# A change to a kernel

A Trainium2 kernel in Tile. Each change is traced through the code before it is run; then its result is given, and at the end why.

## The inputs

From the reference program:

~~~python
D_MODEL = 1024
BATCH = 1
SEQ = 512
DEPTH = 1
CTX_LEN = 256
GRID_W = 64
W_BRANCH = D_MODEL
N_BRANCH = 3
LRU_BLOCKS = 8
LRU_BW = W_BRANCH // LRU_BLOCKS
LRU_C = 8.0
CONV_W = 4
DIFF_HEAD_DIM = 64
DIFF_V_DIM = 2 * DIFF_HEAD_DIM
DIFF_HEADS = W_BRANCH // DIFF_V_DIM
SGU_GROUPS = 8
CHUNK = 128
Q_BLOCK = 128
ROPE_BASE = 10000.0
LN_EPS = 1e-5
RMS_EPS = 1e-5
D_IN = 9 * W_BRANCH + N_BRANCH * D_MODEL
SPLIT_POINTS = tuple(W_BRANCH * i for i in range(1, 10))
f32 = jnp.float32
kernel_name = "hybrid_rglru_diffattn_sgu_diffusion_block"
_first_inputs = setup_inputs
_narrow_inputs = setup_inputs
~~~

The reference program's inputs, by name, type and shape:

~~~text
x: float32 [1, 512, 1024]
c: float32 [1, 1024]
ctx: float32 [1, 256, 1024]
c_ctx: float32 [1024]
w_ada: float32 [1, 1024, 3072]
b_ada: float32 [1, 3072]
w_in: float32 [1, 1024, 12288]
b_in: float32 [1, 12288]
conv_w: float32 [1, 4, 1024]
conv_b: float32 [1, 1024]
lru_wa: float32 [1, 2, 8, 128, 128]
lru_ba: float32 [1, 2, 1024]
lru_wx: float32 [1, 2, 8, 128, 128]
lru_bx: float32 [1, 2, 1024]
lru_lambda: float32 [1, 2, 1024]
diff_lambda: float32 [1, 4, 64]
diff_norm_g: float32 [1, 128]
sgu_ln_g: float32 [1, 1024]
sgu_ln_b: float32 [1, 1024]
sgu_w: float32 [1, 8, 128, 128]
sgu_b: float32 [1, 8, 128]
w_branch: float32 [1, 3, 1024, 1024]
w_out: float32 [1, 1024, 1024]
ln_g: float32 [1, 1024]
ln_b: float32 [1, 1024]
~~~

## The kernel

This version passes the check below. Parts that the changes do not touch are left out, as marked.

~~~python
from contextlib import ExitStack
import numpy as np
import concourse.bass as bass
import concourse.tile as tile
from concourse import mybir
from concourse.masks import make_identity
from concourse._compat import with_exitstack
F32 = mybir.dt.float32
F32R = mybir.dt.float32r
AF = mybir.ActivationFunctionType
ALU = mybir.AluOpType
PSUM = bass.MemoryType.PSUM
P = 128
D = 1024
KT = 8
T = 512
TC = 256
TA = T + TC
H = 8
CW = 256
ALPHA = 2.0 ** 0.25
EPS = 1e-5
@with_exitstack
def block_kernel(ctx, tc, x, c, cctx_in, c_ctx, w_ada, b_ada, w_in, b_in, conv_w, conv_b,
# ... lines 25 to 28 left out
    V, S, G, PE = nc.vector, nc.scalar, nc.gpsimd, nc.tensor
    def f(ap):
        return ap.bitcast(F32)
    ctx.enter_context(tc.manual_schedule(engines={nc.tensor.engine}))
    cp = ctx.enter_context(tc.tile_pool(name="cp", bufs=1))
    gp = ctx.enter_context(tc.tile_pool(name="gp", bufs=1))
    wp = ctx.enter_context(tc.tile_pool(name="wp", bufs=2))
    acc = ctx.enter_context(tc.tile_pool(name="acc", bufs=2, space=PSUM))
    big = ctx.enter_context(tc.tile_pool(name="big", bufs=3, space=PSUM))
    def acc_t(name):
        return acc.tile([P, 512], F32, tag="acc", name=name)
    def big_t(name):
        return big.tile([P, 1024], F32, tag="big", name=name)
    def split(dst_h, dst_l, src):
        S.copy(dst_h, src)
        V.tensor_tensor(dst_l, src, f(dst_h), ALU.subtract)
    def mm3(ps, A, B, asl, bsl, first=True, last=True):
        n = len(asl)
        for i in range(n):
            ah, al = A[0][asl[i]], A[1][asl[i]]
            bh, bl = B[0][bsl[i]], B[1][bsl[i]]
            PE.matmul(ps, ah, bh, start=(first and i == 0), stop=False)
            PE.matmul(ps, ah, bl, start=False, stop=False)
            PE.matmul(ps, al, bh, start=False, stop=(last and i == n - 1))
    def proj_cm(ps, W, X, n0, n1, ks=range(KT)):
        mm3(ps, W, X, [np.s_[:, k, :] for k in ks], [np.s_[:, k, n0:n1] for k in ks],
            0 in ks, KT - 1 in ks)
    def proj_th(ps, X, tt, W, half):
        mm3(ps, X, W, [np.s_[:, 4 * half + k, tt * P:(tt + 1) * P] for k in range(4)],
            [np.s_[:, k, :] for k in range(4)], half == 0, half == 1)
    def proj_tm(ps, X, tt, W, ks=range(KT)):
        mm3(ps, X, W, [np.s_[:, k, tt * P:(tt + 1) * P] for k in ks],
            [np.s_[:, k, :] for k in ks], 0 in ks, KT - 1 in ks)
    reqs, pieces, raws, parts, last = [], [], {}, {}, {}
    state = {"dma": 0, "conv": 0, "use": 0, "lo": G, "keep": None, "slot": 0}
    def want(kind, src, c0, slots=None):
        i, n = len(reqs), 1 if kind == "cm" else 2
        if slots is None:
            slots = [(state["slot"] + j) % 4 for j in range(n)]
        state["slot"] = slots[-1] + 1
        reqs.append((kind, src, c0, slots, [last.get(sl) for sl in slots]))
        for sl in slots:
            last[sl] = i
        pieces.extend([(i, 0)] if kind == "cm" else [(i, 0), (i, 1)])
    def retired(i):
        return i is None or (i < state["use"] - 1 and i != state["keep"])
    def w_dma():
        if state["dma"] >= len(pieces):
# ... lines 77 to 79 left out
        if kind == "cm":
            raw = wp.tile([P, KT, P], F32, tag="raw", bufs=3, name=f"raw{i}")
            nc.sync.dma_start(raw, src[:, c0:c0 + P].rearrange("(k p) c -> p k c", p=P))
        elif kind != "tm":
            raw = wp.tile([P, 2, 512], F32, tag="raw", bufs=3, name=f"raw{i}_{part}")
# ... lines 85 to 87 left out
        else:
            raw = wp.tile([P, KT // 2, CW], F32, tag="raw", bufs=3, name=f"raw{i}_{part}")
# ... lines 90 to 93 left out
    def w_conv(ahead=True):
        j = state["conv"]
        i, part = pieces[j]
        kind, slots = reqs[i][0], reqs[i][3]
        if kind == "cm":
            t = wp.tile([P, 2, KT, P], F32R, tag=f"w{slots[0]}", bufs=1, name=f"w{i}")
            parts[i] = (t[:, 0], t[:, 1])
            h, l = parts[i]
        else:
            if part == 0:
                dims = [P, KT, CW] if kind == "tm" else [P, 4, 512]
                parts[i] = tuple(wp.tile(dims, F32R, tag=f"w{sl}", bufs=1, name=f"w{i}{n}")
# ... lines 106 to 108 left out
        state["hi"] = S.copy(h, raws[j])
        state["lo"].tensor_tensor(l, raws[j], f(h), ALU.subtract)
        state["conv"] += 1
        if ahead:
            w_dma()
    def pump(n=1):
        for _ in range(n):
            if state["conv"] >= len(pieces):
                return
            i, part = pieces[state["conv"]]
            if part == 0 and not all(retired(x) for x in reqs[i][4]):
                return
            w_conv()
    def w_next():
        i = state["use"]
        state["use"] += 1
        while state["conv"] < len(pieces) and pieces[state["conv"]][0] <= i:
            w_conv()
        return parts[i]
    win = w_in[0]
    def want_k(h, slots=None):
        want("cm", win, 3 * D + h * P, slots)
    def want_q(h, slots=None):
        want("cm", win, 2 * D + h * P, slots)
    def want_v(p, slots=None):
        want("tm", win, 4 * D + p * CW, slots)
    def want_gb(h, slots=None):
        want("cm", win, 5 * D + h * P, slots)
    fill = {-1: ([("gb", 0, 0)], []), 0: ([("gb", 1, 0)], []), 1: ([("gb", 2, 0)], [])}
    for p in range(3):
        i, ha_, hb_ = 8 * p, 2 * p + 2, 2 * p + 3
        fill[i + 2] = ([("qk", ha_, 0)], [])
        fill[i + 3] = ([("qk", ha_, 1)], [("v", p, 5)] if p else [])
        fill[i + 4] = ([("qk", ha_, 2)], [])
        fill[i + 5] = ([("v", p + 1, 0)], [("v", p + 1, 1)])
        fill[i + 6] = ([("qk", hb_, 0)], [])
        fill[i + 7] = ([("qk", hb_, 1)], [("v", p + 1, 2)])
        fill[i + 8] = ([("qk", hb_, 2)], [])
        fill[i + 9] = ([("v", p + 1, 3)], [("v", p + 1, 4)])
    for i, j in ((26, 3), (27, 4), (29, 5), (30, 6), (31, 7)):
        fill[i] = ([("gb", j, 0)], [])
    fill[28] = ([("v", 3, 5)], [("gb", 5, 1)])
    plan = []
    for i in sorted(fill):
        for kind, j, n in fill[i][0] + fill[i][1]:
            if n == 0:
                plan.append((kind, j, i))
    for h in range(2):
        want_k(h)
        want_q(h)
    want_v(0)
    turns = iter((2, 3, 0, 1, 2) + (3, 2) * 5 + (3, 2, 3, 0, 1))
    for kind, i, _ in plan:
        if kind == "v":
            want_v(i, (0, 1))
        elif kind == "gb":
            want_gb(i, (next(turns),))
        else:
            want_k(i, (next(turns),))
            want_q(i, (next(turns),))
    want("cm", win, 0)
    for i in range(9):
        if i < 7:
            want("cm", win, (i + 1) * P)
        if i > 1:
            want("cm", win, D + (i - 2) * P)
        if i == 0:
            want("cm", win, 10 * D)
        if i > 0:
            want("cm", w_branch[0, 1], (i - 1) * P)
        if 0 < i < 8:
            want("cm", win, 10 * D + i * P)
    want("cm", win, D + 7 * P)
    def want_th(src, c0):
        for n in range(2):
            want(f"t{n}", src, c0, (2 * n, 2 * n + 1))
    for j in range(2):
        want_th(win, 7 * D + j * 512)
    for g in range(8):
        want("cm", win, 9 * D + g * P)
        want("cm", w_branch[0, 0], g * P)
    for j in range(2):
        want_th(win, 6 * D + j * 512)
    for g in range(8):
        want("cm", win, 8 * D + g * P)
    for g in range(8):
        want("cm", win, 11 * D + g * P)
    for g in range(8):
        want("cm", w_branch[0, 2], g * P)
    want_th(w_out[0], 0)
    for j in range(2, 4):
        want("tm", w_out[0], j * CW)
    ident = cp.tile([P, P], F32, name="ident")
    make_identity(nc, ident)
    ones = cp.tile([P, P], F32, name="ones")
    V.memset(ones, 1.0 / P)
    epst = cp.tile([P, 1], F32, name="epst")
    V.memset(epst, EPS)
    tiny = cp.tile([P, 1], F32, name="tiny")
    V.memset(tiny, 2.0 ** -100)
    halfc = cp.tile([P, 1], F32, name="halfc")
    V.memset(halfc, 0.5)
    hb = cp.tile([P, 8], F32, name="hb")
    vbg = cp.tile([P, 8], F32, name="vbg")
    sc16 = cp.tile([P, 16], F32, name="sc16")
    colB = cp.tile([P, P], F32, name="colB")
    colC = cp.tile([P, P], F32, name="colC")
    gcol = cp.tile([P, 1], F32, name="gcol")
    nlam = cp.tile([P, 1], F32, name="nlam")
    lam1 = cp.tile([P, 1], F32, name="lam1")
    vbias = cp.tile([P, 8], F32, name="vbias")
    n8sp = cp.tile([P, 16], F32, name="n8sp")
    p8sp = cp.tile([P, 16], F32, name="p8sp")
    xh = gp.tile([P, 2, KT, T], F32R, tag="x", name="xhl")
    X = (xh[:, 0], xh[:, 1])
    chl = gp.tile([P, 2, KT, TC], F32R, tag="c", name="chl")
    C = (chl[:, 0], chl[:, 1])
    def bcol(t):
        return colC[:, t:t + 1]
    pre = {}
    with tc.tile_pool(name="hd", bufs=1) as hd:
        colA = hd.tile([P, P], F32, name="colA")
        mods = hd.tile([P, 4, KT], F32, name="mods")
        xtok = hd.tile([P, 4, D], F32, name="xtok")
        ctok = hd.tile([P, 2, D], F32, name="ctok")
        rowA = hd.tile([P, P], F32, name="rowA")
        V.memset(rowA, 0.0)
        nc.sync.dma_start(rowA[0:8, :], c[0].rearrange("(k p) -> k p", p=P))
        nc.sync.dma_start(rowA[8:16, :], c_ctx.rearrange("(k p) -> k p", p=P))
        nc.sync.dma_start(rowA[16:40, :], b_ada[0].rearrange("(k p) -> k p", p=P))
        w32 = hd.tile([P, KT, 32], F32, name="w32")
        V.memset(w32, 0.0)
        rowB = hd.tile([P, P], F32, name="rowB")
        rowC = hd.tile([P, P], F32, name="rowC")
        V.memset(rowB, 0.0)
        V.memset(rowC, 0.0)
        dl = hd.tile([P, 4, 64], F32, name="dl")
        adaw = {}
        def load_ada(r):
            for c0 in (256 * r, 1024 + 256 * r):
                adaw[c0] = hd.tile([P, KT, 256], F32, tag="ada", bufs=6, name=f"ada{c0}")
            n = KT // 2 if r == 0 else KT
            for k0 in range(0, KT, n):
                for c0 in (256 * r, 1024 + 256 * r):
                    nc.sync.dma_start(adaw[c0][:, k0:k0 + n],
                                      w_ada[0][k0 * P:(k0 + n) * P, c0:c0 + 256]
                                      .rearrange("(k p) c -> p k c", p=P))
        def load_x(r):
            cs = slice(256 * r, 256 * r + 256)
            nc.sync.dma_start(xtok[:, :, cs], x[0].rearrange("(t p) d -> p t d", p=P)[:, :, cs])
        def load_c(r):
            cs = slice(256 * r, 256 * r + 256)
            nc.sync.dma_start(ctok[:, :, cs],
                              cctx_in[0].rearrange("(t p) d -> p t d", p=P)[:, :, cs])
# ... lines 263 to 272 left out
        load_ada(1)
        w_conv(False)
        load_c(1)
        load_x(2)
# ... lines 277 to 280 left out
        load_c(3)
        tb = big_t("tcolA")
        PE.transpose(tb[:, 0:P], rowA, ident)
        V.tensor_copy(colA, tb[:, 0:P])
        sg = hd.tile([P, 16], F32, name="sg16")
# ... lines 286 to 290 left out
        def ada_mm(r):
            ps = acc_t(f"ada{r}")
            for k in range(KT):
                for j in range(4):
                    c0 = 256 * r + (1024 if j >= 2 else 0)
                    PE.matmul(ps[32 * j:32 * j + 32, 0:P], w32[:, k, :],
                              adaw[c0][:, k, (j % 2) * P:(j % 2) * P + P],
                              start=(k == 0), stop=(k == KT - 1), tile_position=(0, 32 * j))
            sb = hd.tile([P, P], F32, tag="adas", bufs=2, name=f"adas{r}")
            V.tensor_copy(sb, ps[:, 0:P])
            adas[r] = sb
        def ada_cols(r):
            tp = acc_t(f"adat{r}")
            PE.transpose(tp[:, 0:P], adas[r], ident)
            tv = tp[:, 0:P].rearrange("p (t j i) -> p t j i", t=2, j=2)
            for i in range(2):
                for sc in range(2):
                    o = 16 + 8 * sc + 2 * r
                    V.scalar_tensor_tensor(mods[:, 2 * i + sc, 2 * r:2 * r + 2], tv[:, sc, :, i],
                                           float(sc), colA[:, o:o + 2], op0=ALU.add, op1=ALU.add)
        def to_cm(r, i):
            tok, n = ((xtok, T), (ctok, TC))[i]
            tps = [big_t(f"x{i}_0")] if r == 0 else [acc_t(f"x{i}_{r}{j}") for j in range(2 - i)]
            pss = []
            for j in range(2):
                k = 2 * r + j
                ps = tps[j][:, 0:n] if len(tps) == 2 else tps[0][:, j * n:j * n + n]
                for tt in range(n // P):
                    PE.transpose(ps[:, tt * P:(tt + 1) * P], tok[:, tt, k * P:(k + 1) * P], ident)
                pss.append(ps)
            return pss
        def modulate(r, i, pss):
            dst, n = ((xh, T), (chl, TC))[i]
            for j in range(2):
                k = 2 * r + j
                xm = hd.tile([P, n], F32, tag=f"xm{i}", bufs=2, name=f"xm{i}_{k}")
                V.tensor_scalar(xm, pss[j], mods[:, 2 * i + 1, k:k + 1], mods[:, 2 * i, k:k + 1],
                                op0=ALU.mult, op1=ALU.add)
                S.copy(dst[:, 0, k, :], xm)
                (V if i == 0 else G).tensor_tensor(dst[:, 1, k, :], xm, f(dst[:, 0, k, :]),
                                                   ALU.subtract)
        x0 = to_cm(0, 0)
        ada_mm(0)
# ... lines 334 to 347 left out
        state["use"] = 4
        bks = [big_t(f"pre{i}") for i in range(3)]
        for h in range(2):
            pre["k", h], pre["q", h] = bks[h][:, 0:512], bks[h][:, 512:1024]
            pre["kc", h] = bks[2][:, 512 * h:512 * h + TC]
        def more(name, r):
            j, h = int(name[-1] == "1") * 2 + int(name[0] == "q"), int(name[-1])
            ks = range(2 * r, 2 * r + 2)
            if name[:2] == "kc":
                proj_cm(pre["kc", h], parts[j], C, 0, TC, ks)
            else:
                proj_cm(pre[name[0], h], parts[j], X, 0, T, ks)
# ... lines 360 to 387 left out
        state["lo"] = G
        tb = acc_t("tcolB")
        PE.transpose(tb[:, 0:P], rowC, ident)
        PE.transpose(tb[:, P:2 * P], rowB, ident)
        V.tensor_copy(colC, tb[:, 0:P])
        V.tensor_copy(colB, tb[:, P:2 * P])
        pr = hd.tile([P, 2, 64], F32, name="pr")
        V.tensor_tensor(pr, dl[:, 0:4:2, :], dl[:, 1:4:2, :], ALU.mult)
        l2 = hd.tile([P, 2], F32, name="l2")
        V.tensor_reduce(l2, pr, mybir.AxisListType.X, ALU.add)
        e2 = hd.tile([P, 2], F32, name="e2")
        S.activation(e2, l2, AF.Exp)
        V.scalar_tensor_tensor(nlam, e2[:, 1:2], -(0.8 - 0.6), e2[:, 0:1], op0=ALU.add,
                               op1=ALU.subtract)
        V.tensor_scalar(lam1, nlam, 1.0, None, op0=ALU.add)
        V.tensor_scalar(vbias, colC[:, 32:40], lam1, None, op0=ALU.mult)
        V.tensor_scalar(hb, colC[:, 40:48], 0.5, None, op0=ALU.mult)
        V.tensor_scalar(gcol, colB[:, 104:105], 1.0 - (0.8 - 0.6), None, op0=ALU.mult)
        V.tensor_scalar(vbg, vbias, gcol, None, op0=ALU.mult)
    sp16 = {n: cp.tile([P, 16], F32, name="sp" + n) for n in ("ab", "mx", "y", "z2")}
    def softplus():
        lam = colB[:, 72:88]
        ab, mx, y, z2 = (sp16[n] for n in ("ab", "mx", "y", "z2"))
        z, q = p8sp, n8sp
        ops = [lambda: V.tensor_scalar(ab, lam, -1.0, None, op0=ALU.mult),
               lambda: V.tensor_scalar(mx, ab, 0.0, None, op0=ALU.max),
               lambda: V.tensor_tensor(ab, ab, lam, ALU.max),
               lambda: S.activation(y, ab, AF.Exp, scale=-1.0),
               lambda: V.tensor_scalar(z, y, 2.0, None, op0=ALU.add),
               lambda: V.reciprocal(z, z),
               lambda: V.tensor_tensor(z, z, y, ALU.mult),
               lambda: V.tensor_tensor(z2, z, z, ALU.mult),
               lambda: V.memset(q, 2.0 / 19)]
        for n in range(17, 0, -2):
            ops.append(lambda: V.tensor_tensor(q, q, z2, ALU.mult))
            ops.append(lambda n=n: V.tensor_scalar(q, q, 2.0 / n, None, op0=ALU.add))
        ops += [lambda: V.tensor_tensor(q, q, z, ALU.mult),
                lambda: V.tensor_tensor(q, q, mx, ALU.add),
                lambda: V.tensor_scalar(p8sp, q, 8.0, None, op0=ALU.mult),
                lambda: V.tensor_scalar(n8sp, q, -8.0, None, op0=ALU.mult)]
        for fn in ops:
            chore(0.08, "softplus", fn)
    ob = gp.tile([P, H, T], F32, tag="h", name="ob")
    shmask = [(i + 16) % 32 for i in range(32)]
    mp = tc.alloc_tile_pool(name="mp", bufs=1, side="right", reuse_waits="tile")
    a1 = tc.alloc_tile_pool(name="a1", bufs=1, side="right", reuse_waits="tile")
    at = tc.alloc_tile_pool(name="at", bufs=1, reuse_waits="tile")
    msb = mp.tile([P, 2, T], F32, tag="msb", name="msb")
    ropc = a1.tile([P, T], F32, name="ropc")
    rops = a1.tile([P, T], F32, name="rops")
# ... lines 438 to 441 left out
    def chore(cost, tag, fn, after=-1):
        chores.append((cost, tag, fn, after))
    turn = [None, -1]
    def drain(budget):
        while chores and budget > 0:
            tags, held = [], []
            for _, t, _, after in chores:
                if after > turn[1]:
                    held.append(t)
                elif t not in tags and t not in held:
                    tags.append(t)
            if not tags:
                return
            tag = tags[1] if len(tags) > 1 and turn[0] == tags[0] else tags[0]
            j = next(j for j, ch in enumerate(chores) if ch[1] == tag)
            cost, turn[0], fn, _ = chores.pop(j)
            budget -= cost
            fn()
    def drain_tag(tag):
        while any(ch[1] == tag for ch in chores):
            drain(0.01)
    zq = []
    def z_evac(ps, b, name):
        if name in ("k1", "q1"):
            z = ob[:, 6 + (name == "q1"), :]
            S.activation(z, ps, AF.Identity, bias=b)
            return z
        if len(zq) >= 2:
            drain_tag(zq.pop(0))
        z = a1.tile([P, T], F32, tag="z", bufs=2, name="z" + name)
        S.activation(z, ps, AF.Identity, bias=b)
        zq.append(name)
        return z
    def rope(z, name):
        t = {}
        def c0():
            t[0] = a1.tile([P, T], F32, tag="t1", bufs=2, name="t1" + name)
            V.stream_shuffle(t[0], z, shmask)
            V.tensor_tensor(z, z, ropc, ALU.mult)
        chore(1.3, name, c0)
        chore(0.6, name, lambda: V.tensor_tensor(t[0], t[0], rops, ALU.mult))
        chore(0.6, name, lambda: V.tensor_tensor(z, z, t[0], ALU.add),
              -1 if turn[1] < 0 else turn[1] + 1)
    def q_evac(h, ps):
# ... lines 486 to 488 left out
        def hi():
            qds[h] = at.tile([P, 2, T], F32R, tag="qd", bufs=2, name="qd" + n)
            S.mul(qds[h][:, 0, :], z, 0.125)
        def lo():
            qd = qds[h]
            V.scalar_tensor_tensor(qd[:, 1, :], z, 0.125, f(qd[:, 0, :]),
                                   op0=ALU.mult, op1=ALU.subtract)
        chore(0.1, n, hi, 4 * h - 5)
        chore(0.7, n, lo)
    def k_split(n, h, z, sl):
        def hi():
            if h not in kds:
                kds[h] = at.tile([P, 2, TA], F32R, tag="kd", bufs=2, name=f"kd{h}")
            S.copy(kds[h][:, 0, sl], z)
        def lo():
            kd = kds[h]
            V.tensor_tensor(kd[:, 1, sl], z, f(kd[:, 0, sl]), ALU.subtract)
        w = (sl.stop - sl.start) / 960
        chore(0.1, n, hi, 4 * h - 5)
        chore(w + 0.15, n, lo)
    def k_evac(h, ps):
        n = f"k{h}"
        z = z_evac(ps, bcol(24 + h), n)
        rope(z, n)
        k_split(n, h, z, slice(0, T))
    def kc_evac(h, ps):
        drain_tag(f"c{h - 1}")
        zc = a1.tile([P, TC], F32, tag="zc", bufs=1, name=f"zc{h}")
        S.activation(zc, ps, AF.Identity, bias=bcol(24 + h))
        k_split(f"c{h}", h, zc, slice(T, TA))
    def v_alloc(p, hs=(0, 1)):
        for h in (2 * p + i for i in hs):
            vhl[h] = (at.tile([P, 6, P], F32R, tag="vh", bufs=3, name=f"vh{h}"),
                      at.tile([P, 6, P], F32R, tag="vl", bufs=3, name=f"vl{h}"))
    def v_evac(p, tt, ps, hs=(0, 1)):
        for hh in hs:
            vh, vl = vhl[2 * p + hh]
            split(vh[:, tt, :], vl[:, tt, :], ps[:, hh * P:(hh + 1) * P])
    later = []
    def v_group(p, W, tt):
        if p == 0 and 2 <= tt < 5:
            ps = big_t(f"v{p}_{tt}")
        else:
            ps = acc_t(f"v{p}_{tt}")
        if tt < 4:
            proj_tm(ps[:, 0:CW], X, tt, W)
        else:
            proj_tm(ps[:, 0:CW], C, tt - 4, W)
        pump()
        if p > 0 and tt == 0:
            v_evac(p, tt, ps, (0,))
            later.append(lambda: (v_alloc(p, (1,)), v_evac(p, tt, ps, (1,))))
        else:
            v_evac(p, tt, ps)
    def ob_gate(h):
        G.tensor_tensor(ob[:, h, :], ob[:, h, :], sbs[h], ALU.mult)
    done = set()
    def units(kind, i):
        W = {}
        if kind == "qk":
            def u0():
                W[0] = w_next()
                ps = acc_t(f"k{i}")
                proj_cm(ps, W[0], X, 0, T)
                pump()
                k_evac(i, ps)
            def u1():
                ps = acc_t(f"kc{i}")
                proj_cm(ps[:, 0:TC], W[0], C, 0, TC)
                pump()
                kc_evac(i, ps[:, 0:TC])
            def u2():
                ps = acc_t(f"q{i}")
                proj_cm(ps, w_next(), X, 0, T)
                pump()
                q_evac(i, ps)
            return [(5.2, u0), (2.6, u1), (5.2, u2)]
        if kind == "v":
            def mk(tt):
                def u():
                    if tt == 0:
                        vhl["w", i] = w_next()
                        v_alloc(i, (0, 1) if i == 0 else (0,))
                        if i > 0:
                            state["keep"] = state["use"] - 1
                    v_group(i, vhl["w", i], tt)
                    if tt == 5:
                        state["keep"] = None
                return u
            return [(2.6, mk(tt)) for tt in range(6)]
        def half():
            W[0], W[1] = acc_t(f"gb{i}"), w_next()
            proj_cm(W[0], W[1], X, 0, T, range(KT // 2))
        def u():
            if 0 not in W:
                W[0], W[1] = acc_t(f"gb{i}"), w_next()
                proj_cm(W[0], W[1], X, 0, T, range(KT // 2))
            ps = W[0]
            proj_cm(ps, W[1], X, 0, T, range(KT // 2, KT))
            pump()
            sg = at.tile([P, T], F32, tag="sg", bufs=3, name=f"sgb{i}")
# ... lines 590 to 607 left out
    def hp(on):
        return tc.high_priority() if on else ExitStack()
    def scores(i):
        h, qt = divmod(i, 4)
        for t in (f"q{h}", f"k{h}", f"c{h}"):
            drain_tag(t)
        qs = slice(qt * P, (qt + 1) * P)
        sps = [big_t(f"s{i}_{m}") for m in range(2)]
        for sl in (slice(0, 512), slice(512, TA)):
            for j, (jq, jk) in enumerate(((0, 0), (0, 1), (1, 0))):
                for m in range(2):
                    a = slice(64 * m, 64 * m + 64)
                    PE.matmul(sps[m][:, sl], qds[h][a, jq, qs], kds[h][a, jk, sl],
                              start=(j == 0), stop=(j == 2), tile_position=(64 * m, 0))
        return sps
    def softmax(i, sps):
        sm = at.tile([P, 2], F32, tag="sm", bufs=2, name=f"sm{i}")
        mxn = at.tile([P, 2], F32, tag="mxn", bufs=2, name=f"mxn{i}")
        es[i] = []
        for m in range(2):
            V.tensor_reduce(mxn[:, m:m + 1], sps[m][:, 0:TA], mybir.AxisListType.X, ALU.max,
                            negate=True)
            e = at.tile([P, TA], F32, tag=f"e{m}", bufs=2 - m, name=f"e{m}_{i}")
            S.activation(e, sps[m][:, 0:TA], AF.Exp, bias=mxn[:, m:m + 1], accum_out=sm[:, m:m + 1])
            es[i].append(e)
        V.reciprocal(sm[:, 0:1], sm[:, 0:1])
        S.mul(es[i][0], es[i][0], sm[:, 0:1])
        sms[i] = sm
    def combine(i):
        sm, (e0, e1) = sms[i], es[i]
        V.reciprocal(sm[:, 1:2], sm[:, 1:2])
        V.tensor_tensor(sm[:, 1:2], sm[:, 1:2], nlam, ALU.mult)
        V.scalar_tensor_tensor(e0, e1, sm[:, 1:2], e0, op0=ALU.mult, op1=ALU.add)
    def transp(i):
        tp = big_t(f"t{i}")
        for kt in range(6):
            PE.transpose(tp[:, kt * P:(kt + 1) * P], es[i][0][:, kt * P:(kt + 1) * P], ident)
        return tp
    def wt_split(i, tp):
        h, qt = divmod(i, 4)
        if qt == 0:
            wts[h] = (at.tile([P, 6, T], F32R, tag="wth", name=f"wth{h}"),
                      at.tile([P, 6, T], F32R, tag="wtl", name=f"wtl{h}"))
        qs = slice(qt * P, (qt + 1) * P)
        src = tp[:, 0:TA].rearrange("p (k q) -> p k q", k=6)
        with hp(1):
            S.copy(wts[h][0][:, :, qs], src)
        with hp(1):
            V.tensor_tensor(wts[h][1][:, :, qs], src, f(wts[h][0][:, :, qs]), ALU.subtract)
    def values(h, alloc=acc_t):
        ps = alloc(f"o{h}")[:, 0:T]
        ix = [np.s_[:, kt, :] for kt in range(6)]
        mm3(ps, vhl[h], wts[h], ix, ix)
        sq = mp.tile([P, T], F32, tag="sq", name=f"sq{h}")
        S.activation(sq, ps, AF.Square, bias=vbias[:, h:h + 1])
        S.activation(ob[:, h, :], ps, AF.Identity, bias=vbg[:, h:h + 1], scale=gcol)
        return sq
    def rms(h, sq):
        pm = (acc_t if h < 7 else big_t)(f"ms{h}")
        r = slice(32 * (h % 4), 32 * (h % 4) + 32)
        PE.matmul(pm[r, 0:T], ones[:, 0:32], sq, start=True, stop=True,
                  tile_position=(0, 32 * (h % 4)))
        order[0] = S.copy(msb[r, h // 4, :], pm[r, 0:T])
        done.add(h)
        if h in sbs:
            ob_gate(h)
    def after_scores(i, sqs):
        h, qt = divmod(i, 4)
        if qt == 0 and h > 0:
            sqs.append((h - 1, values(h - 1)))
        wt_split(i, transp(i))
    def finish(sqs):
        while sqs:
            rms(*sqs.pop(0))
    lraw, lws, xcs, xhl2, RIA, has, sgs = {}, {}, {}, {}, {}, {}, {}
    NJ = T + 2 + TC
    def lru_dma(g):
        wl = l1.tile([P, 4, P], F32, tag="lw", bufs=1, name=f"lw{g}")
        for j, w in enumerate((lru_wa, lru_wx)):
            nc.sync.dma_start(wl[:, j:4:2, :], w[0, :, g].rearrange("d p q -> p d q"))
        lraw[g] = wl
    def lru_hi(g):
        lws[g] = [l1.tile([P, 4, P], F32R, tag="lwh", bufs=1, name=f"lwh{g}"), None]
        S.copy(lws[g][0], lraw[g])
    def lru_w(g):
        if g not in lws:
            lru_hi(g)
        lws[g][1] = lr.tile([P, 4, P], F32R, tag="lwl", bufs=1, name=f"lwl{g}")
        V.tensor_tensor(lws[g][1], lraw[g], f(lws[g][0]), ALU.subtract)
        if g < 7:
            lru_dma(g + 1)
    def pad_alloc():
        pad = l1.tile([P, 773], F32, name="pad")
        for a, b in ((0, 2), (514, 516), (772, 773)):
            V.memset(pad[:, a:b], 0.0)
        return pad
    def conv_in(g, ps, lat):
        if lat:
            S.activation(pad[:, 2:514], ps, AF.Identity, bias=bcol(g))
        else:
            S.activation(pad[:, 516:772], ps, AF.Identity, bias=bcol(g))
    def conv(g):
        xc = l1.tile([P, NJ], F32, tag="xc", bufs=2, name=f"xc{g}")
        V.tensor_scalar(xc, pad[:, 0:NJ], colB[:, g:g + 1], colB[:, 32 + g:33 + g],
                        op0=ALU.mult, op1=ALU.add)
        for jj in range(1, 4):
            V.scalar_tensor_tensor(xc, pad[:, jj:jj + NJ], colB[:, 8 * jj + g:8 * jj + g + 1], xc,
                                   op0=ALU.mult, op1=ALU.add)
        xcs[g] = xc
    sqs = []
    us = {}
    for kind, j, _ in plan:
        us[kind, j] = units(kind, j)
    def do_fill(lst):
        for kind, j, n in lst:
            us[kind, j][n][1]()
    do_fill(fill[-1][0])
    for i in range(4 * H):
        sps = scores(i)
        turn[1] = i
        with hp(1):
            softmax(i, sps)
        drain(1.6)
        with hp(1):
            combine(i)
        before, behind = fill.get(i, ([], []))
        do_fill(before)
        if i > 0:
            after_scores(i - 1, sqs)
        while later:
            later.pop(0)()
        drain(2.5)
        for u in behind:
            do_fill([u])
            finish(sqs)
            drain(1.0)
        finish(sqs)
        if i == 20:
            softplus()
        if i == 28:
            a1.release()
            l1 = tc.alloc_tile_pool(name="l1", bufs=1, side="right", reuse_waits="tile")
            lru_dma(0)
            pad = pad_alloc()
        pump()
    drain(99)
    after_scores(31, sqs)
    W = w_next()
    ps = acc_t("xa0")
    proj_cm(ps, W, X, 0, T)
    pump()
    with tc.high_priority():
        conv_in(0, ps, True)
    ps = acc_t("xac0")
    proj_cm(ps[:, 0:TC], W, C, 0, TC)
    with tc.high_priority():
        conv_in(0, ps[:, 0:TC], False)
        conv(0)
        lru_hi(0)
    sqs.append((7, values(7, big_t)))
    finish(sqs)
    def act(out, in_, fn, **kw):
        with tc.issue_after(order[0].ins):
            order[0] = S.activation(out, in_, fn, **kw)
    dr = ctx.enter_context(tc.tile_pool(name="dr", bufs=1, space=bass.MemoryType.DRAM))
    rs_d = dr.tile([H, T], F32, name="rs_d")
    act(msb, msb, AF.Ln, bias=epst)
    act(msb, msb, AF.Exp, scale=-0.5)
    for h in range(H):
        r = 32 * (h % 4)
        G.dma_start(rs_d[h:h + 1, :], msb[r:r + 1, h // 4, :])
    at.release()
    g2 = ctx.enter_context(tc.tile_pool(name="g2", bufs=1, reuse_waits="tile"))
    hs = g2.tile([P, 2, KT, T], F32R, tag="hs", name="hsB")
    HS = (hs[:, 0], hs[:, 1])
    pa_d = dr.tile([KT, P, T], F32, name="pa_d")
    lr = tc.alloc_tile_pool(name="lr", bufs=1, reuse_waits="tile")
    state["lo"] = V
    def hs_b(n, hs_):
        rsb = mp.tile([P, len(hs_), T], F32, tag=("sq", "msb")[len(hs_) - 1], name=f"rsb{n}")
        for j, h in enumerate(hs_):
            nc.sync.dma_start(rsb[:, j, :], rs_d[h].partition_broadcast(P))
        for j, h in enumerate(hs_):
            V.tensor_tensor(ob[:, h, :], ob[:, h, :], rsb[:, j, :], ALU.mult)
            split(hs[:, 0, h, :], hs[:, 1, h, :], ob[:, h, :])
    def conv_split(g):
        xch = lr.tile([P, NJ], F32R, tag="xch", bufs=1, name=f"xch{g}")
        xcl = lr.tile([P, NJ], F32R, tag="xcl", bufs=1, name=f"xcl{g}")
        S.copy(xch, xcs[g])
        V.tensor_tensor(xcl, xcs[g], f(xch), ALU.subtract)
        xhl2[g] = (xch, xcl)
    def gates(g, d):
        RI = []
        for w in range(2):
            ps = big_t(f"ri{g}{d}{w}")
            for sl in (slice(0, 512), slice(512, NJ)):
                mm3(ps[:, sl], lws[g], xhl2[g], [np.s_[:, 2 * d + w, :]], [np.s_[:, sl]])
            t = lr.tile([P, NJ], F32, tag=f"ri{w}", bufs=3, name=f"rt{g}{d}{w}")
            c = 40 + 16 * w + 8 * d + g
            act(t, ps[:, 0:NJ], AF.Sigmoid, bias=colB[:, c:c + 1])
            RI.append(t)
        R, I = RI
        V.tensor_tensor(I, I, xcs[g], ALU.mult)
        RIA[g, d] = (R, I, lr.tile([P, NJ], F32, tag="a", bufs=3, name=f"a{g}{d}"))
    def decay(g):
        for d in range(2):
            R, _, A = RIA[g, d]
            act(A, R, AF.Exp, scale=n8sp[:, 8 * d + g:8 * d + g + 1])
            act(R, R, AF.Tanh, scale=p8sp[:, 8 * d + g:8 * d + g + 1])
        for d in range(2):
            R, _, A = RIA[g, d]
            a2 = lr.tile([P, NJ], F32, tag="a2", bufs=1, name=f"a2{g}{d}")
            S.activation(a2, A, AF.Square)
            V.scalar_tensor_tensor(R, a2, 1.0, R, op0=ALU.add, op1=ALU.mult)
    def lru_sqrt(g):
        for d in range(2):
            R = RIA[g, d][0]
            act(R, R, AF.Sqrt, bias=tiny)
    def lru_scan(g):
        ha = lr.tile([P, T], F32, tag="ha", bufs=2, name=f"ha{g}")
        for d in range(2):
            h, bt, a = RIA[g, d]
            V.tensor_tensor(bt, bt, h, ALU.mult)
            if d == 0:
                V.tensor_tensor_scan(h[:, 514:770], a[:, 514:770], bt[:, 514:770], 0.0,
                                     ALU.mult, ALU.add)
                V.tensor_tensor_scan(ha, a[:, 0:512], bt[:, 0:512],
                                     h[:, 769:770], ALU.mult, ALU.add)
            else:
                V.tensor_tensor_scan(h[:, 514:770][:, ::-1], a[:, 514:770][:, ::-1],
                                     bt[:, 514:770][:, ::-1], 0.0, ALU.mult, ALU.add)
                V.tensor_tensor_scan(h[:, 0:512][:, ::-1], a[:, 0:512][:, ::-1],
                                     bt[:, 0:512][:, ::-1], h[:, 514:515], ALU.mult, ALU.add)
                V.tensor_tensor(ha, ha, h[:, 0:512], ALU.add)
        has[g] = ha
    def sig(ps, c, tag, name):
        t = (mp if tag == "sq" else lr).tile([P, T], F32, tag=tag, bufs=1, name=name)
        act(t, ps, AF.Sigmoid, bias=bcol(c))
        return t
    def branch_a(g):
        ps = acc_t(f"ga{g}")
        proj_cm(ps, w_next(), X, 0, T)
        pump()
        t = sig(ps, 8 + g, "sq", f"sga{g}")
        V.scalar_tensor_tensor(has[g], ps, bcol(8 + g), has[g], op0=ALU.add, op1=ALU.mult)
        V.tensor_tensor(has[g], has[g], t, ALU.mult)
        G.dma_start(pa_d[g], has[g])
    macc = None
    def merge_gate(g):
        ps = acc_t(f"gt1{g}")
        proj_cm(ps, w_next(), X, 0, T)
        pump()
        sgs[g] = sig(ps, 80 + g, "sgm", f"sgm1{g}")
    def merge_b(g):
        ps = acc_t(f"y1{g}")
        proj_cm(ps, w_next(), HS, 0, T)
        pump()
        V.tensor_tensor(macc[:, g, :], ps, sgs[g], ALU.mult)
    with tc.high_priority():
        lru_w(0)
        conv_split(0)
    for i in range(9):
        if i > 0:
            lru_sqrt(i - 1)
            lru_scan(i - 1)
        if i < 7:
            W = w_next()
            ps = (acc_t if i else big_t)(f"xa{i + 1}")[:, 0:T]
            proj_cm(ps, W, X, 0, T)
            pump()
            conv_in(i + 1, ps, True)
            ps = (acc_t if i else big_t)(f"xac{i + 1}")
            proj_cm(ps[:, 0:TC], W, C, 0, TC)
            conv_in(i + 1, ps[:, 0:TC], False)
            conv(i + 1)
        if i > 1:
            branch_a(i - 2)
        if i == 0:
            merge_gate(0)
        if i < 8:
            gates(i, 0)
        if i > 0:
            merge_b(i - 1)
        if i < 8:
            gates(i, 1)
            if i > 0:
                merge_gate(i)
            decay(i)
        if i < 7:
            lru_w(i + 1)
            conv_split(i + 1)
        if i == 0:
            for n, hs_ in enumerate(((0, 1), (2,), (3, 4), (5,), (6, 7))):
                hs_b(n, hs_)
            macc = gp.tile([P, KT, T], F32, tag="h", name="macc")
    branch_a(7)
    lr.release()
    l1.release()
    mp.release()
    g3 = ctx.enter_context(tc.tile_pool(name="g3", bufs=1, reuse_waits="tile"))
    sp = tc.alloc_tile_pool(name="sp", bufs=1, reuse_waits="tile")
    def silu_gate(col0, hsrc, hset, name, ps=None, before=None):
        for g in range(8):
            if ps is None:
                ps = (big_t if name == "ga" and g < 4 else acc_t)(f"{name}{g}")[:, 0:T]
                proj_cm(ps, w_next(), X, 0, T)
                pump()
            if before is not None:
                before(g)
            sg = sp.tile([P, T], F32, tag="sg", bufs=2, name=f"sg{name}{g}")
            b = bcol(col0 * 8 + g)
            S.activation(sg, ps, AF.Sigmoid, bias=b)
            V.scalar_tensor_tensor(sg, ps, b, sg, op0=ALU.add, op1=ALU.mult)
            V.tensor_tensor(sg, sg, hsrc(g), ALU.mult)
            split(hset[:, 0, g, :], hset[:, 1, g, :], sg)
            ps = None
    def bcast(src, name):
        t = sp.tile([P, D], F32, tag="bc", bufs=2, name=name)
        nc.sync.dma_start(t, src.partition_broadcast(P))
        return t
    bvv = bcast(b_in[0, 7 * D:8 * D], "bvv")
    pa = g3.tile([P, KT, T], F32, tag="h2", name="pa")
    hsA = g2.tile([P, 2, KT, T], F32R, tag="hs", name="hsA")
    for g in range(7):
        nc.sync.dma_start(pa[:, g, :], pa_d[g])
    G.dma_start(pa[:, 7, :], pa_d[7])
    def proj_tokens(dst, bias, name, then=None):
        for j in range(2):
            cs = slice(j * 512, j * 512 + 512)
            bk = [big_t(f"{name}{j}_{t}") for t in range(2)]
            for half in range(2):
                W = w_next()
                for tt in (0, 2, 1, 3):
                    ps = bk[tt // 2][:, tt % 2 * 512:tt % 2 * 512 + 512]
                    proj_th(ps, X, tt, W, half)
                    pump()
                    if half == 1:
                        done = V.tensor_tensor(dst[:, tt, cs], ps, bias[:, cs], ALU.add)
                if then is not None:
                    then(2 * j + half, done if half else None)
    vz = sp.tile([P, 4, D], F32, name="vz")
    def hs_a(step, done):
        if step != 1:
            return
        with tc.issue_after(state["hi"].ins):
            for g in range(8):
                S.copy(hsA[:, 0, g, :], pa[:, g, :])
        with tc.issue_after(done.ins):
            for g in range(8):
                V.tensor_tensor(hsA[:, 1, g, :], pa[:, g, :], f(hsA[:, 0, g, :]), ALU.subtract)
    proj_tokens(vz, bvv, "sv", hs_a)
    lg = bcast(sgu_ln_g[0], "lg")
    lb = bcast(sgu_ln_b[0], "lb")
    mv = sp.tile([P, 4, 2], F32, name="mv")
    rs = sp.tile([P, 4], F32, name="rs")
    def ln_stats():
        for tt in range(4):
            st = sp.tile([P, 2, 6], F32, tag="st", bufs=2, name=f"st{tt}")
            for i in range(2):
                V.bn_stats(st[:, i, :], vz[:, tt, i * 512:(i + 1) * 512])
            V.bn_aggr(mv[:, tt, :], st)
        S.activation(rs, mv[:, :, 1], AF.Sqrt, bias=epst)
        V.reciprocal(rs, rs)
    def ln_apply(tt):
        V.tensor_scalar(vz[:, tt, :], vz[:, tt, :], mv[:, tt, 0:1], rs[:, tt:tt + 1],
                        op0=ALU.subtract, op1=ALU.mult)
        V.tensor_tensor(vz[:, tt, :], vz[:, tt, :], lg, ALU.mult)
        V.tensor_tensor(vz[:, tt, :], vz[:, tt, :], lb, ALU.add)
    wss = []
    wsall = sp.tile([P, 8, P], F32, name="wsall")
    nc.sync.dma_start(wsall, sgu_w[0].rearrange("g p q -> p g q"))
    def sgu_w_prep(g):
        ws = wsall[:, g, :]
        tp = big_t(f"wst{g}")
        PE.transpose(tp[:, 0:P], ws, ident)
        wsh = sp.tile([P, P], F32R, tag=f"wsh{g}", name=f"wsh{g}")
        wsl = sp.tile([P, P], F32R, tag=f"wsl{g}", name=f"wsl{g}")
        split(wsh, wsl, tp[:, 0:P])
        wss.append((wsh, wsl))
    ln_stats()
    for g in range(8):
        ps = acc_t(f"gt0{g}")
        proj_cm(ps, w_next(), X, 0, T)
        pump()
        sgm = sp.tile([P, T], F32, tag="sg", bufs=2, name=f"sgm0{g}")
        S.activation(sgm, ps, AF.Sigmoid, bias=bcol(72 + g))
        ps = acc_t(f"y0{g}")
        proj_cm(ps, w_next(), (hsA[:, 0], hsA[:, 1]), 0, T)
        pump()
# ... lines 997 to 1001 left out
    u = gp.tile([P, 4, D], F32, tag="c", name="u")
    proj_tokens(u, bcast(b_in[0, 6 * D:7 * D], "bu"), "u")
    def sgu_mm(g):
        vnh = sp.tile([P, 4, P], F32R, tag="vnh", bufs=1, name=f"vnh{g}")
        vnl = sp.tile([P, 4, P], F32R, tag="vnl", bufs=1, name=f"vnl{g}")
        gs = slice(g * P, (g + 1) * P)
        split(vnh, vnl, vz[:, :, gs])
        ps = big_t(f"sgu{g}")[:, 0:T].rearrange("p (n c) -> p n c", n=4)
        mm3(ps, wss[g], (vnh, vnl), [np.s_[:, :]], [np.s_[:, :, :]])
        V.scalar_tensor_tensor(u[:, :, gs], ps, colB[:, 88 + g:89 + g], u[:, :, gs], op0=ALU.add,
                               op1=ALU.mult)
    sut = {}
    def su_before(g):
        if g < 7:
            sgu_mm(g + 1)
        tp = big_t(f"su{g}")
        for tt in range(4):
            PE.transpose(tp[:, tt * P:(tt + 1) * P], u[:, tt, g * P:(g + 1) * P], ident)
        sut[g] = tp[:, 0:T]
    sgu_mm(0)
    hsC = g2.tile([P, 2, KT, T], F32R, tag="hs", name="hsC")
    silu_gate(8, lambda g: sut[g], hsC, "gc", before=su_before)
    sgc = g3.tile([P, KT, T], F32, tag="h2", name="sgc")
    for g in range(8):
        ps = acc_t(f"gt2{g}")
        proj_cm(ps, w_next(), X, 0, T)
        pump()
        S.activation(sgc[:, g, :], ps, AF.Sigmoid, bias=bcol(88 + g))
    sp.release()
    op = ctx.enter_context(tc.tile_pool(name="op", bufs=1, reuse_waits="tile"))
    lg = op.tile([P, D], F32, name="lgo")
    nc.sync.dma_start(lg, ln_g[0].partition_broadcast(P))
    lb = op.tile([P, D], F32, name="lbo")
    nc.sync.dma_start(lb, ln_b[0].partition_broadcast(P))
    gt = op.tile([P, D], F32, name="gt")
    nc.sync.dma_start(gt, b_ada[0, 2 * D:3 * D].partition_broadcast(P))
    adg = {}
    w32 = op.tile([P, KT, 32], F32, name="w32o")
    V.memset(w32, 0.0)
    V.tensor_copy(w32[:, :, 0], sc16[:, 0:8])
    def gate_load(r):
        for j in range(4):
            c0 = 2 * D + j * 256 + r * P
            t = op.tile([P, KT, P], F32, tag=f"adg{j}", name=f"adg{r}{j}")
            nc.sync.dma_start(t, w_ada[0][:, c0:c0 + P].rearrange("(k p) c -> p k c", p=P))
            adg[j] = t
    def gate_row(r):
        ps = big_t(f"gr{r}")
        for k in range(KT):
            for j in range(4):
                PE.matmul(ps[32 * j:32 * j + 32, 0:P], w32[:, k, :], adg[j][:, k, :],
                          start=(k == 0), stop=(k == KT - 1), tile_position=(0, 32 * j))
        sb = op.tile([P, P], F32, tag="grs", bufs=2, name=f"grs{r}")
        V.tensor_copy(sb, ps[:, 0:P])
        gb = op.tile([P, 4, P], F32, tag="grb", bufs=1, name=f"grb{r}")
# ... lines 1057 to 1061 left out
    xr = gp.tile([P, 4, D], F32, tag="c", name="xr")
    mhl = gp.tile([P, 2, KT, T], F32R, tag="x", name="mhl")
    for g in range(8):
        ps = acc_t(f"y2{g}")
        proj_cm(ps, w_next(), (hsC[:, 0], hsC[:, 1]), 0, T)
        pump()
        V.tensor_tensor(sgc[:, g, :], ps, sgc[:, g, :], ALU.mult)
        V.tensor_tensor(macc[:, g, :], macc[:, g, :], sgc[:, g, :], ALU.add)
        split(mhl[:, 0, g, :], mhl[:, 1, g, :], macc[:, g, :])
        if g == 1:
            nc.sync.dma_start(xr, x[0].rearrange("(t p) d -> p t d", p=P))
# ... lines 1073 to 1077 left out
    M = (mhl[:, 0], mhl[:, 1])
    sto = op.tile([P, 4, 3, 6], F32, name="sto")
    def residual(tt, c0, n, ps, j):
        cs = slice(c0, c0 + n)
        tm = op.tile([P, 512], F32, tag="tm", bufs=2, name=f"tm{tt}_{j}")
        V.tensor_tensor(tm[:, 0:n], ps, gt[:, cs], ALU.mult)
        V.scalar_tensor_tensor(xr[:, tt, cs], xr[:, tt, cs], ALPHA, tm[:, 0:n], op0=ALU.mult,
                               op1=ALU.add)
        V.bn_stats(sto[:, tt, j, :], xr[:, tt, cs])
    def outp(tt, j, W):
        ps = acc_t(f"out{tt}_{j}")[:, 0:CW]
        proj_tm(ps, M, tt, W)
        pump()
        residual(tt, j * CW, CW, ps, j - 1)
    bk = [big_t(f"out{t}") for t in range(2)]
    for half in range(2):
        W = w_next()
# ... lines 1095 to 1102 left out
    for tt in range(4):
        outp(tt, 2, W2)
        outp(tt, 3, W3)
        mv = op.tile([P, 2], F32, tag="mvo", bufs=2, name=f"mvo{tt}")
        V.bn_aggr(mv, sto[:, tt])
        rs = op.tile([P, 1], F32, tag="rso", bufs=2, name=f"rso{tt}")
        S.activation(rs, mv[:, 1:2], AF.Sqrt, bias=epst)
        V.reciprocal(rs, rs)
        nm = op.tile([P, 1], F32, tag="nmo", bufs=2, name=f"nmo{tt}")
# ... lines 1112 to 1116 left out
        G.tensor_tensor(b, b, lb[:, cut:D], ALU.add)
        V.scalar_tensor_tensor(a, a, mv[:, 0:1], lg[:, 0:cut], op0=ALU.subtract, op1=ALU.mult)
        V.scalar_tensor_tensor(a, a, rs, lb[:, 0:cut], op0=ALU.mult, op1=ALU.add)
        rows = out[0, tt * P:(tt + 1) * P, :]
# ... lines 1121 to 1125 left out
_INS = ["x", "c", "ctx", "c_ctx", "w_ada", "b_ada", "w_in", "b_in", "conv_w", "conv_b",
        "lru_wa", "lru_ba", "lru_wx", "lru_bx", "lru_lambda", "diff_lambda", "diff_norm_g",
        "sgu_ln_g", "sgu_ln_b", "sgu_w", "sgu_b", "w_branch", "w_out", "ln_g", "ln_b"]
_OUTS = [((1, T, D), "float32")]
# ... lines 1130 to 1143 left out
def kernel(**inputs):
# ... lines 1145 to 1147 left out
    from concourse.bass_utils import run_bass_kernel_spmd as _run
    nc = _bacc.Bacc("TRN2", target_bir_lowering=False, num_devices=1)
    arrays, args = {}, []
    given = {name: np.ascontiguousarray(inputs[name]) for name in _INS}
    given["rope_c"], given["rope_s"] = _rope_tables()
    for name, a in given.items():
        arrays[f"in_{name}_dram"] = a
        args.append(nc.dram_tensor(f"in_{name}_dram", a.shape, _mybir.dt.from_np(a.dtype),
                                   kind="ExternalInput").ap())
    for i, (shape, dtype) in enumerate(_OUTS):
        dt = _mybir.dt.from_np(np.dtype(dtype))
        args.append(nc.dram_tensor(f"out_{i}_dram", shape, dt, kind="ExternalOutput").ap())
    with _tile.TileContext(nc) as tc:
        block_kernel(tc, *args)
    r = _run(nc, [arrays], core_ids=[0])
    return r.results[0]["out_0_dram"]
~~~

## The check

Each version is built for the chip and then run in the instruction-level simulator with its race detector on. The run must end, and the outputs must be finite and agree with the reference within bounds. A version can fail by a data race, a semaphore race, a deadlock, NaN or inf, wrong values, a read of memory that it has not written, or a refusal by the build. The simulator fills memory that was never written with NaN and refuses most reads of bytes that still belong to an earlier tile. Tile gives a tile its slot at its first write; tiles of one tag take their slots in the order in which the code first writes them, while other ready work may be reordered; a deadlock over slots is found when the kernel is built.

## Change 1, to the kernel above

~~~diff
--- before.py
+++ after.py
@@ -174,9 +174,11 @@
             want("cm", win, D + (i - 2) * P)
         if i == 0:
             want("cm", win, 10 * D)
+        if i == 1:
+            want("cm", win, 11 * D - 7 * P)
         if i > 0:
             want("cm", w_branch[0, 1], (i - 1) * P)
-        if 0 < i < 8:
+        if 1 < i < 8:
             want("cm", win, 10 * D + i * P)
     want("cm", win, D + 7 * P)
     def want_th(src, c0):
@@ -671,11 +673,6 @@
         done.add(h)
         if h in sbs:
             ob_gate(h)
-    def after_scores(i, sqs):
-        h, qt = divmod(i, 4)
-        if qt == 0 and h > 0:
-            sqs.append((h - 1, values(h - 1)))
-        wt_split(i, transp(i))
     def finish(sqs):
         while sqs:
             rms(*sqs.pop(0))
@@ -732,8 +729,11 @@
             combine(i)
         before, behind = fill.get(i, ([], []))
         do_fill(before)
+        held = i > 4 and i % 4 == 1
         if i > 0:
-            after_scores(i - 1, sqs)
+            tp = transp(i - 1)
+            if not held:
+                wt_split(i - 1, tp)
         while later:
             later.pop(0)()
         drain(2.5)
@@ -742,6 +742,9 @@
             finish(sqs)
             drain(1.0)
         finish(sqs)
+        if held:
+            sqs.append((i // 4 - 1, values(i // 4 - 1)))
+            wt_split(i - 1, tp)
         if i == 20:
             softplus()
         if i == 28:
@@ -751,7 +754,7 @@
             pad = pad_alloc()
         pump()
     drain(99)
-    after_scores(31, sqs)
+    wt_split(31, transp(31))
     W = w_next()
     ps = acc_t("xa0")
     proj_cm(ps, W, X, 0, T)
@@ -788,13 +791,15 @@
         for j, h in enumerate(hs_):
             nc.sync.dma_start(rsb[:, j, :], rs_d[h].partition_broadcast(P))
         for j, h in enumerate(hs_):
-            V.tensor_tensor(ob[:, h, :], ob[:, h, :], rsb[:, j, :], ALU.mult)
-            split(hs[:, 0, h, :], hs[:, 1, h, :], ob[:, h, :])
+            G.tensor_tensor(ob[:, h, :], ob[:, h, :], rsb[:, j, :], ALU.mult)
+            with tc.issue_after(parted[1].ins):
+                split(hs[:, 0, h, :], hs[:, 1, h, :], ob[:, h, :])
+    parted = {}
     def conv_split(g):
         xch = lr.tile([P, NJ], F32R, tag="xch", bufs=1, name=f"xch{g}")
         xcl = lr.tile([P, NJ], F32R, tag="xcl", bufs=1, name=f"xcl{g}")
         S.copy(xch, xcs[g])
-        V.tensor_tensor(xcl, xcs[g], f(xch), ALU.subtract)
+        parted[g] = V.tensor_tensor(xcl, xcs[g], f(xch), ALU.subtract)
         xhl2[g] = (xch, xcl)
     def gates(g, d):
         RI = []
@@ -845,7 +850,7 @@
         act(t, ps, AF.Sigmoid, bias=bcol(c))
         return t
     def branch_a(g):
-        ps = acc_t(f"ga{g}")
+        ps = (acc_t if g < 6 else big_t)(f"ga{g}")[:, 0:T]
         proj_cm(ps, w_next(), X, 0, T)
         pump()
         t = sig(ps, 8 + g, "sq", f"sga{g}")
@@ -886,7 +891,7 @@
             merge_gate(0)
         if i < 8:
             gates(i, 0)
-        if i > 0:
+        if i > 1:
             merge_b(i - 1)
         if i < 8:
             gates(i, 1)
@@ -896,6 +901,8 @@
         if i < 7:
             lru_w(i + 1)
             conv_split(i + 1)
+        if i == 1:
+            merge_b(0)
         if i == 0:
             for n, hs_ in enumerate(((0, 1), (2,), (3, 4), (5,), (6, 7))):
                 hs_b(n, hs_)
~~~

### Trace

1. The diff, hunk by hunk.
 - Request list: at `i == 1` a request for column `11 * D - 7 * P` is placed before `w_branch[0, 1]` block 0, and the `10 * D + i * P` request now starts at i = 2. Touches weight slots `w0` to `w3`.
 - `after_scores` is removed. Its `values` and `wt_split` calls go into the main loop.
 - Main loop: `held = i > 4 and i % 4 == 1`. `transp(i - 1)` stays in place. On held trips `values` and `wt_split` move after `later`, `drain` and the `behind` units. Touches tags `acc`, `big`, `vh`, `vl`, `wth`, `wtl`, `sq`.
 - After the loop: `wt_split(31, transp(31))`.
 - `hs_b`: the multiply goes to GpSimd, and `split` runs under `issue_after(parted[1].ins)`. `conv_split` records its subtract in `parted`.
 - `branch_a`: g = 6 and 7 take a `big` tile, cut to `[:, 0:T]`.
 - `merge_b(0)` moves to after `conv_split(2)` in trip 1.

2. Do requests and consumption still agree? `11 * D - 7 * P` is 11264 - 896 = 10368, and `10 * D + P` is 10240 + 128 = 10368. Trip 1 requests 2P, then column 10368, then branch block 0. Consumption in trip 1 is `xa2`, then `merge_gate(1)`, then `merge_b(0)` at the end. Trip 0 is unchanged with P and 10D. Trip 2 requests 3P, D, branch block 1 and 10D + 2P, consumed by `xa3`, `branch_a(0)`, `merge_b(1)` and `merge_gate(2)`. Trip 8 has D + 6P and branch block 7, then the final D + 7P. The lists match.

3. Is `parted[1]` set before `hs_b` uses it? `conv_split(1)` runs at `conv_split(i + 1)` in trip 0, ahead of the `hs_b` loop, so the key exists. The edge applies to the Vector subtract of `split` and points back to an earlier Vector instruction; that alone forms no cycle. The new GpSimd operands `ob` and `rsb` are both float32 in SBUF, so the engine's lack of PSUM access does not matter.

4. Does `wt_split` keep its order against `values`? At i = 5, `values(0)` reads `wts[0]`, then `wt_split(4, tp)` has h = 1, qt = 0 and writes a new `wth` tile in the single slot. The reader is still traced first. At i = 1 `held` is false and no `values` was due there. At i = 29, `values(6)` precedes `wt_split(28)`. After the loop, 31 has qt = 3, so plain `wt_split` suffices.

5. What else now lies between `transp` and `values` at i = 5? From the fill table with p = 0, `fill[i + 5]` is `([("v", 1, 0)], [("v", 1, 1)])`. Trip 5 is therefore:
 - `do_fill(before)`: `v_alloc(1, (0,))` makes `vh2`. `v_group` takes accumulator `v1_0`, evacuates head 2, and queues `later.append(lambda: (v_alloc(p, (1,)), v_evac(p, tt, ps, (1,))))`.
 - `transp(4)`, with no `values(0)` yet.
 - `later.pop(0)()`: creates `vh3`, `vl3` and evacuates `v1_0` into head 3.
 - behind: `v_group(1, W, 1)` takes accumulator `v1_1`, and `v_evac(p, tt, ps)` writes heads 2 and 3 from it.
 - `finish(sqs)` finds an empty list.
 - `values(0)`, then `wt_split(4, tp)`.

6. Which slot can `vh3` get? Tags `vh` and `vl` have `bufs=3`. Heads 0 and 1 hold two from pair 0, and head 2 takes the third. `vh3` must reuse head 0's slot. That tile is read by `mm3(ps, vhl[h], wts[h], ix, ix)` in `values(0)`, and a tile's release depends on all its accessors. In the old order `values(0)` ran before `later`, so head 0 was free by code order. Now the first write of `vh3` waits for matmuls that come later in the code.

7. Can `values(0)` still run ahead of that wait? It calls `alloc(f"o{h}")` with the default `acc_t`, and `acc` has `bufs=2`. Tiles of that tag are first written in the order `v1_0`, `v1_1`, `o0`. Neither earlier one takes `big`, since that needs `p == 0`.
 - `v1_0` is released only after `v_evac(1, 0, ps, (1,))` reads it, and that writes `vh3`.
 - `v1_1` is released only after its evacuation of head 3, which writes `vh3` as well.
 - Both slots are held, so `o0` has none until `vh3` is written.
 - `vh3` has no slot until `values(0)` has read head 0, and those matmuls write `o0`.
 
 The cycle is closed: `vh3` to `values(0)` to `o0` to `v1_0` or `v1_1` to `vh3`. TensorE also runs in code order under `manual_schedule`, and reordering Scalar or Vector work supplies neither slot. The lines left out of `units` concern the `gb` branch, and no `gb` unit is in trip 5.

8. Does another slot break the cycle? Head 1's `vh` is read by `values(1)` at i = 9, and head 2's by `values(2)` at i = 13, both later. An acc tile older than `v1_0` cannot help either, because both slots belong to `v1_0` and `v1_1` when `o0` asks. The same pattern returns at i = 13, where `("v", 2, 0)` and `("v", 2, 1)` surround the held `values(2)`. Trip 9 has `("v", 1, 3)` and `("v", 1, 4)` with nothing in `later`, so it would not block on its own.

9. Remaining places, briefly. `rms(0)` now falls in trip 6 and its `sq` is not reused until `values(1)`, so the single `sq` slot stands. `branch_a(6)` and `branch_a(7)` take `[:, 0:512]` of a two-bank tile, one bank for the matmuls, within the one-bank limit that the Trainium skill's PSUM page gives. `merge_b(0)` is the first writer of `macc`, behind the readers of `ob` that share tag `h`.

10. Weighing: the slot cycle at i = 5 holds on every schedule and is met while slots are given out, before any value is computed. No competing fault was found in the other hunks. The forecast is a deadlock over slots, found at the build.

Verdict before the run: it deadlocks (chance of passing: 3 in 100).

### Result

The version deadlocked.

~~~text
DeadlockException: Deadlock detected!
Tile w13_1638 (needed by I-1639, InstTensorCopy from kernel.py::109) is waiting for a slot of tag 'w3' of pool 'wp' (bufs=1); all of that tag's slots are held by w11_1339.
Tile w14_1832 (needed by I-1833, InstTensorCopy from kernel.py::109) is waiting for a slot of tag 'w2' of pool 'wp' (bufs=1); all of that tag's slots are held by w12_1382.
Tile raw15_1_1641 (needed by I-1642, InstDMACopy from kernel.py::90) is waiting for a slot of tag 'raw' of pool 'wp' (bufs=3); all of that tag's slots are held by raw13_1279, raw14_1342, raw15_0_1385.
Tile wth1_1413 (needed by I-1415, InstTensorCopy from kernel.py::656) is waiting for a slot of tag 'wth' of pool 'at' (bufs=1); all of that tag's slots are held by wth0_1064.
Tile w15h_1954 (needed by I-1956, InstTensorCopy from kernel.py::109) is waiting for a slot of tag 'w0' of pool 'wp' (bufs=1); all of that tag's slots are held by w10h_1256.
Tile o0_1391 (needed by I-1392, InstMatmult from kernel.py::50) is waiting for a slot of tag 'acc' of pool 'acc' (bufs=2); all of that tag's slots are held by v1_0_1314, v1_1_1357.
Tile vh3_1353 (needed by I-1355, InstTensorCopy from kernel.py::43) is waiting for a slot of tag 'vh' of pool 'at' (bufs=3); all of that tag's slots are held by vh0_698, vh1_700, vh2_1312.
If the tiles on a line above must be live at the same time, raise bufs= for their tag or give some of them another tag.
  line 1167, in kernel: with _tile.TileContext(nc) as tc:
~~~

## Trying a fix

Steps 6 and 7 found it: vh3_1353 waits on vh0_698, whose reader writes o0_1391, and both acc slots are held by v1_0_1314 and v1_1_1357. The held values must draw from another pool. Using big_t keeps the new placement and covers trips 13 and 21 too.

~~~diff
--- before.py
+++ after.py
@@ -744,5 +744,5 @@
         finish(sqs)
         if held:
-            sqs.append((i // 4 - 1, values(i // 4 - 1)))
+            sqs.append((i // 4 - 1, values(i // 4 - 1, big_t)))
             wt_split(i - 1, tp)
         if i == 20:
~~~

At trip 5, s5_0, s5_1 and t4 take the three big slots. The score tiles are freed by softmax without values(0), so o0 gets a slot and vh0 is released. The next score tiles follow wt_split(4), which needs only values(0). The pool's size is unchanged. The risk left is a hidden fault in the later hunks: merge_gate(1) now precedes merge_b(0) with one sgm slot, though y10 can take the other acc slot. Chance of passing: 83 in 100.

The patched version passed the check.

The run confirms that `values` with a `big` tile builds and agrees with the reference; the patched version was not run on a chip. The patch cures the fault for the check and keeps the new placement. It gives up a `big` slot on each held trip, though `later` is filled only on trips 5, 13 and 21. Two statements need correction. "must draw from another pool" is too strong: calling `values(0)` before `later.pop(0)()` also breaks the cycle. "The next score tiles follow wt_split(4), which needs only values(0)" is false: it also reads `t4`, and `s6_0` can take the slot of `s5_1`.

## Why change 1 failed

The deciding rule is Tile's, and the message bears it out: a slot returns only when its tile's readers are done, and one tag's tiles are first written in code order.

In the passing kernel `after_scores` issued `values(0)` before `later.pop(0)()`, and ahead of the `behind` unit. So `o0` preceded `v1_1` in the `acc` tag, and head 0 was read before its slot was wanted.

On a chip. The build stops while the instructions are being ordered, so no program exists and nothing reaches a chip.

The trace in hindsight. Steps 6 and 7 decided it. The word "surround" in step 8 is off: in the failing version `("v", 2, 0)` and `("v", 2, 1)` both come before the held `values(2)`. Step 8's further claim, that the pattern returns at i = 13, was not tested, since the failing build stopped at i = 5 and the patched version gives every held `values` a `big` tile. The pass bears out the request order of step 2, the `issue_after` edge of step 3, the order of step 4 and the moves in step 9, `rms(0)` in trip 6 included, as far as the check goes and only together. Step 7 set aside left-out lines of `units` as belonging to `gb`, and nothing rested on them.

To carry over. When a reader that frees a slot is moved later in the code, list the tiles first written in between: check whether one needs the slot it frees, and whether anything that the reader itself needs waits on that tile, such as a slot of its own output's tag (as here) or an earlier instruction of an engine kept in code order.
